# Convolution-tap staging through Pool, and the memory, state and tap transfers moved from the sync queue to the scalar queue

A Trainium2 kernel in raw Bass, reviewed for correctness before it was run.

## The reference

~~~python
import math
import jax, jax.numpy as jnp
from jax import lax
import numpy as np
D_MODEL = 1024
BATCH = 1
SEQ = 1024
DEPTH = 1
DEC_BATCH = 8
DEC_SEQ = 8
PAST_LEN = 8192
PAGE_SIZE = 128
D_MIX = D_MODEL
RG_WIDTH = D_MIX // 2
RG_HEADS = 8
RG_HEAD_DIM = RG_WIDTH // RG_HEADS
CONV_WIDTH = 4
RG_C = 8.0
GLA_WIDTH = D_MIX - RG_WIDTH
GLA_HEADS = 4
GLA_DV = GLA_WIDTH // GLA_HEADS
GLA_DK = GLA_DV // 2
GLA_KEY_WIDTH = GLA_HEADS * GLA_DK
GLA_GATE_RANK = 16
GLA_GATE_NORMALIZER = 16.0
GLA_CHUNK = 32
D_FF = 2816
N_MEM = 256
XA_HEADS = 4
XA_HEAD_DIM = D_MODEL // XA_HEADS
EPS = 1e-6
OFF_RG_X = 0
OFF_RG_Y = OFF_RG_X + RG_WIDTH
OFF_Q = OFF_RG_Y + RG_WIDTH
OFF_K = OFF_Q + GLA_KEY_WIDTH
OFF_V = OFF_K + GLA_KEY_WIDTH
OFF_G = OFF_V + GLA_WIDTH
OFF_A = OFF_G + GLA_WIDTH
D_IN = OFF_A + GLA_GATE_RANK
kernel_name = "hymba_rglru_gla_macaron_memxattn_step"
def rmsnorm(x, g):
    xf = x.astype(jnp.float32)
    xf = xf * lax.rsqrt(jnp.mean(xf * xf, axis=-1, keepdims=True) + EPS)
    return xf.astype(x.dtype) * g
def swiglu_ffn(x, g, w_gate, w_up, w_down):
    h = rmsnorm(x, g)
    return (jax.nn.silu(h @ w_gate) * (h @ w_up)) @ w_down
def causal_dwconv(xb, buf, w, b):
    T = xb.shape[1]
    xp = jnp.concatenate([buf, xb], axis=1)
    y = b + xp[:, 0:T] * w[0]
    for j in range(1, CONV_WIDTH):
        y = y + xp[:, j:j + T] * w[j]
    return y, xp[:, -(CONV_WIDTH - 1):]
def rglru(xc, h0, w_a, b_a, w_x, b_x, lam):
    B, T, _ = xc.shape
    xh = xc.reshape(B, T, RG_HEADS, RG_HEAD_DIM)
    r = jax.nn.sigmoid(jnp.einsum('bthi,hij->bthj', xh, w_a) + b_a).reshape(B, T, RG_WIDTH)
    i = jax.nn.sigmoid(jnp.einsum('bthi,hij->bthj', xh, w_x) + b_x).reshape(B, T, RG_WIDTH)
    log_a = -RG_C * jax.nn.softplus(-lam.astype(jnp.float32)) * r.astype(jnp.float32)
    a = jnp.exp(log_a)
    mult = jnp.sqrt(-jnp.expm1(2.0 * log_a))
    u = mult * (i * xc).astype(jnp.float32)
    u = u.at[:, 0].add(a[:, 0] * h0.astype(jnp.float32))
    def combine(lhs, rhs):
        return (lhs[0] * rhs[0], rhs[0] * lhs[1] + rhs[1])
    _, hs = lax.associative_scan(combine, (a, u), axis=1)
    return hs, hs[:, -1]
def gla_chunked(q, k, v, log_a, S0):
    B, T, H, DK = q.shape
    DV = v.shape[-1]
    C = math.gcd(T, GLA_CHUNK)
    n = T // C
    def to_chunks(t):
        return t.reshape(B, n, C, H, t.shape[-1]).swapaxes(0, 1)
    mask = jnp.tril(jnp.ones((C, C), dtype=bool))
    def step(S, inp):
        qc, kc, vc, lac = inp
        b = jnp.cumsum(lac, axis=1)
        b_last = b[:, -1]
        qt = qc * jnp.exp(b)
        kt = kc * jnp.exp(-b)
        attn = jnp.where(mask, jnp.einsum('bihk,bjhk->bhij', qt, kt), 0.0)
        o = jnp.einsum('bihk,bhkv->bihv', qt, S) + jnp.einsum('bhij,bjhv->bihv', attn, vc)
        kd = kc * jnp.exp(b_last[:, None] - b)
        S = jnp.exp(b_last)[..., None] * S + jnp.einsum('bjhk,bjhv->bhkv', kd, vc)
        return S, o
    S, o = lax.scan(step, S0, (to_chunks(q), to_chunks(k), to_chunks(v), to_chunks(log_a)))
    return o.swapaxes(0, 1).reshape(B, T, H, DV), S
def memory_kv(mem, mem_norm, w_ck, w_cv):
    B = mem.shape[0]
    m = rmsnorm(mem, mem_norm)
    k = (m @ w_ck).reshape(B, N_MEM, XA_HEADS, XA_HEAD_DIM)
    v = (m @ w_cv).reshape(B, N_MEM, XA_HEADS, XA_HEAD_DIM)
    return k, v
def cross_attend(x, mem_k, mem_v, g, w_cq, w_co):
    B, T, _ = x.shape
    q = (rmsnorm(x, g) @ w_cq).reshape(B, T, XA_HEADS, XA_HEAD_DIM)
    s = jnp.einsum('bthd,bmhd->bhtm', q, mem_k).astype(jnp.float32) * (XA_HEAD_DIM ** -0.5)
    pr = jax.nn.softmax(s, axis=-1).astype(mem_v.dtype)
    o = jnp.einsum('bhtm,bmhd->bthd', pr, mem_v).reshape(B, T, D_MODEL)
    return o @ w_co
def token_mixer(h, conv_buf, rg_h0, gla_S0, p):
    B, T, _ = h.shape
    pin = h @ p['w_in']
    xb = pin[..., OFF_RG_X:OFF_RG_Y]
    yb = pin[..., OFF_RG_Y:OFF_Q]
    q = pin[..., OFF_Q:OFF_K].reshape(B, T, GLA_HEADS, GLA_DK)
    k = pin[..., OFF_K:OFF_V].reshape(B, T, GLA_HEADS, GLA_DK)
    v = pin[..., OFF_V:OFF_G].reshape(B, T, GLA_HEADS, GLA_DV)
    g = pin[..., OFF_G:OFF_A]
    a_low = pin[..., OFF_A:D_IN]
    xc, new_conv = causal_dwconv(xb, conv_buf, p['conv_w'], p['conv_b'])
    hs, rg_h = rglru(xc, rg_h0, p['rg_w_a'], p['rg_b_a'], p['rg_w_x'], p['rg_b_x'], p['rg_lambda'])
    rg_out = rmsnorm(hs.astype(h.dtype) * jax.nn.gelu(yb), p['rg_out_norm'])
    z = (a_low @ p['gla_w_a2'] + p['gla_b_a2']).astype(jnp.float32)
    log_a = (jax.nn.log_sigmoid(z) / GLA_GATE_NORMALIZER).reshape(B, T, GLA_HEADS, GLA_DK)
    o, S = gla_chunked(q.astype(jnp.float32) * (GLA_DK ** -0.5), k.astype(jnp.float32),
                       v.astype(jnp.float32), log_a, gla_S0.astype(jnp.float32))
    gla_out = rmsnorm(o.astype(h.dtype), p['gla_out_norm']).reshape(B, T, GLA_WIDTH) * jax.nn.silu(g)
    out = jnp.concatenate([rg_out, gla_out], axis=-1) @ p['w_out']
    return out, new_conv, rg_h.astype(h.dtype), S.astype(h.dtype)
def decoder_layer(x, mem_k, mem_v, conv_buf, rg_h0, gla_S0, p):
    x = x + 0.5 * swiglu_ffn(x, p['ffn1_norm'], p['ffn1_w_gate'], p['ffn1_w_up'], p['ffn1_w_down'])
    mix, new_conv, new_h, new_S = token_mixer(rmsnorm(x, p['mix_norm']), conv_buf, rg_h0, gla_S0, p)
    x = x + mix
    x = x + cross_attend(x, mem_k, mem_v, p['xattn_norm'], p['w_cq'], p['w_co'])
    x = x + 0.5 * swiglu_ffn(x, p['ffn2_norm'], p['ffn2_w_gate'], p['ffn2_w_up'], p['ffn2_w_down'])
    return x, new_conv, new_h, new_S
def setup_inputs(seed: int = 0) -> dict:
    key = jax.random.key(seed)
    ks = iter(jax.random.split(key, 48))
    f32 = jnp.float32
    def nrm(shape, scale):
        return jax.random.normal(next(ks), shape, f32) * scale
    def gain(n):
        return 1.0 + nrm((n,), 0.02)
    u = jax.random.uniform(next(ks), (RG_WIDTH,), f32, 0.9, 0.999)
    rg_lambda = jnp.log(u) - jnp.log1p(-u)
    return {
        "x_prompt": nrm((BATCH, SEQ, D_MODEL), 1.0),
        "x_sample": nrm((DEC_BATCH, DEC_SEQ, D_MODEL), 1.0),
        "cache_mem_k": nrm((DEC_BATCH, N_MEM, XA_HEADS, XA_HEAD_DIM), 1.0),
        "cache_mem_v": nrm((DEC_BATCH, N_MEM, XA_HEADS, XA_HEAD_DIM), 1.0),
        "state_conv": nrm((DEC_BATCH, CONV_WIDTH - 1, RG_WIDTH), 1.0),
        "state_rglru": nrm((DEC_BATCH, RG_WIDTH), 0.5),
        "state_gla": nrm((DEC_BATCH, GLA_HEADS, GLA_DK, GLA_DV), 0.5),
        "mem_prompt": nrm((BATCH, N_MEM, D_MODEL), 1.0),
        "ffn1_norm": gain(D_MODEL),
        "ffn1_w_gate": nrm((D_MODEL, D_FF), D_MODEL ** -0.5),
        "ffn1_w_up": nrm((D_MODEL, D_FF), D_MODEL ** -0.5),
        "ffn1_w_down": nrm((D_FF, D_MODEL), D_FF ** -0.5),
        "mix_norm": gain(D_MODEL),
        "w_in": nrm((D_MODEL, D_IN), D_MODEL ** -0.5),
        "conv_w": nrm((CONV_WIDTH, RG_WIDTH), CONV_WIDTH ** -0.5),
        "conv_b": nrm((RG_WIDTH,), 0.01),
        "rg_w_a": nrm((RG_HEADS, RG_HEAD_DIM, RG_HEAD_DIM), RG_HEAD_DIM ** -0.5),
        "rg_b_a": nrm((RG_HEADS, RG_HEAD_DIM), 0.01),
        "rg_w_x": nrm((RG_HEADS, RG_HEAD_DIM, RG_HEAD_DIM), RG_HEAD_DIM ** -0.5),
        "rg_b_x": nrm((RG_HEADS, RG_HEAD_DIM), 0.01),
        "rg_lambda": rg_lambda,
        "rg_out_norm": gain(RG_WIDTH),
        "gla_w_a2": nrm((GLA_GATE_RANK, GLA_KEY_WIDTH), GLA_GATE_RANK ** -0.5),
        "gla_b_a2": nrm((GLA_KEY_WIDTH,), 0.01),
        "gla_out_norm": gain(GLA_DV),
        "w_out": nrm((D_MIX, D_MODEL), D_MIX ** -0.5),
        "xattn_norm": gain(D_MODEL),
        "mem_norm": gain(D_MODEL),
        "w_cq": nrm((D_MODEL, D_MODEL), D_MODEL ** -0.5),
        "w_ck": nrm((D_MODEL, D_MODEL), D_MODEL ** -0.5),
        "w_cv": nrm((D_MODEL, D_MODEL), D_MODEL ** -0.5),
        "w_co": nrm((D_MODEL, D_MODEL), D_MODEL ** -0.5),
        "ffn2_norm": gain(D_MODEL),
        "ffn2_w_gate": nrm((D_MODEL, D_FF), D_MODEL ** -0.5),
        "ffn2_w_up": nrm((D_MODEL, D_FF), D_MODEL ** -0.5),
        "ffn2_w_down": nrm((D_FF, D_MODEL), D_FF ** -0.5),
        "final_norm": gain(D_MODEL),
    }
def reference(x_prompt, x_sample, cache_mem_k, cache_mem_v, state_conv, state_rglru, state_gla,
              mem_prompt, ffn1_norm, ffn1_w_gate, ffn1_w_up, ffn1_w_down, mix_norm, w_in,
              conv_w, conv_b, rg_w_a, rg_b_a, rg_w_x, rg_b_x, rg_lambda, rg_out_norm,
              gla_w_a2, gla_b_a2, gla_out_norm, w_out, xattn_norm, mem_norm, w_cq, w_ck, w_cv,
              w_co, ffn2_norm, ffn2_w_gate, ffn2_w_up, ffn2_w_down, final_norm):
    p = dict(ffn1_norm=ffn1_norm, ffn1_w_gate=ffn1_w_gate, ffn1_w_up=ffn1_w_up,
             ffn1_w_down=ffn1_w_down, mix_norm=mix_norm, w_in=w_in, conv_w=conv_w,
             conv_b=conv_b, rg_w_a=rg_w_a, rg_b_a=rg_b_a, rg_w_x=rg_w_x, rg_b_x=rg_b_x,
             rg_lambda=rg_lambda, rg_out_norm=rg_out_norm, gla_w_a2=gla_w_a2,
             gla_b_a2=gla_b_a2, gla_out_norm=gla_out_norm, w_out=w_out,
             xattn_norm=xattn_norm, w_cq=w_cq, w_co=w_co, ffn2_norm=ffn2_norm,
             ffn2_w_gate=ffn2_w_gate, ffn2_w_up=ffn2_w_up, ffn2_w_down=ffn2_w_down)
    dt = x_prompt.dtype
    Bp = x_prompt.shape[0]
    mem_k_p, mem_v_p = memory_kv(mem_prompt, mem_norm, w_ck, w_cv)
    xp = x_prompt
    conv_p = jnp.zeros((Bp, CONV_WIDTH - 1, RG_WIDTH), dt)
    h_p = jnp.zeros((Bp, RG_WIDTH), dt)
    S_p = jnp.zeros((Bp, GLA_HEADS, GLA_DK, GLA_DV), dt)
    for _ in range(DEPTH):
        xp, conv_p, h_p, S_p = decoder_layer(xp, mem_k_p, mem_v_p, conv_p, h_p, S_p, p)
    y_prompt = rmsnorm(xp, final_norm)
    xs = x_sample
    conv_s, h_s, S_s = state_conv, state_rglru, state_gla
    for _ in range(DEPTH):
        xs, conv_s, h_s, S_s = decoder_layer(xs, cache_mem_k, cache_mem_v, conv_s, h_s, S_s, p)
    y_sample = rmsnorm(xs, final_norm)
    return (y_prompt, y_sample, mem_k_p, mem_v_p, conv_p, h_p, S_p, conv_s, h_s, S_s)
_drawn_inputs = setup_inputs
def setup_inputs(seed=0):
    import zlib
    import numpy as np
    out = dict(_drawn_inputs(seed))
    spreads = {}
    factors = {'ffn1_norm': 4.962,
     'rg_b_a': 8.0,
     'rg_b_x': 8.0,
     'rg_out_norm': 5.089,
     'gla_b_a2': 8.0,
     'gla_out_norm': 8.0,
     'xattn_norm': 8.0,
     'mem_norm': 3.099,
     'ffn2_norm': 8.0,
     'final_norm': 2.683}
    for name, (base, spread) in spreads.items():
        noise = np.random.default_rng([zlib.crc32(name.encode()), seed]).standard_normal(out[name].shape)
        drawn = base * np.exp(spread * noise) if base else spread * noise
        out[name] = __import__('jax').numpy.asarray(drawn.astype(out[name].dtype))
    for name, factor in factors.items():
        out[name] = (out[name] * factor).astype(out[name].dtype)
    return out
~~~

## The kernel before

This version passed the check below.

Parts that the change does not touch are left out, as marked.

~~~python
from contextlib import ExitStack
import concourse.bass as bass
from concourse import mybir
P = 128
D = 1024
KT = D // P
FF = 2816
FT = FF // P
SEQ, NSEQ, TS = 1024, 8, 8
SAMPLE = NSEQ * TS
TOK = SEQ + SAMPLE
MEM = 256
HEADS = 4
RANK = 16
CH = 32
EPS = 1e-6
OFFS = [0, 384, 768]
NS = [384, 384, 320]
NMAX = 384
NPROMPT = [384, 384, 256]
TT = NMAX // P
F32 = mybir.dt.float32
F32R = mybir.dt.float32r
ALU = mybir.AluOpType
ACT = mybir.ActivationFunctionType
AX = mybir.AxisListType
GAINS = {"ffn1": 0, "mix": 8, "mem": 16, "xan": 24, "ffn2": 32, "fin": 40}
V_RGO, V_GLO = 48, 52
V_CW, V_CB = 53, 69
V_BA, V_BX, V_LAM, V_BA2 = 73, 77, 81, 85
V_EPS = 87
NV = 88
C_ONES, C_ID, C_ROW, C_M32, C_M8, C_SCAN, C_SCAN2 = 0, 128, 256, 264, 392, 456, 840
NC_A = 256
NCONST = 1160
ITS = FT // 2
FFN_TILES = 6 * ITS
STAGE_TILES = {"rg": (0, 8), "gla": (8, 12), "out": (20, 8), "memk": (28, 8), "memv": (36, 8), "cq": (44, 8), "co": (52, 8)}
STAGES = [("rg", 0), ("gla", 0), ("rg", 1), ("out", 0), ("gla", 1), ("rg", 2), ("out", 1), ("gla", 2),
          ("memk", 0), ("memv", 0), ("out", 2), ("cq", 0), ("co", 0), ("cq", 1), ("co", 1), ("cq", 2), ("co", 2)]
FIRST = {}
# ... lines 42 to 45 left out
MIX_TILES = _t
RING = 4
# ... lines 48 to 53 left out
NORMS = {}
AFTER_XA = [("xan", 1), ("xan", 2), ("ffn2", 0)]
# ... lines 56 to 78 left out
TURN = {}
# ... lines 80 to 114 left out
for _n in range(3):
# ... lines 116 to 125 left out
    if _n == 2:
        _turn("st", "mem", 0, full=False)
    _gla_a(_n, 2)
    if _n < 2:
        _turn("st", "rgo", _n, full=False)
    else:
        _spread_turns("mem", 0)
    _gla_b(_n, 1)
    if _n < 2:
# ... lines 135 to 163 left out
def program(nc, a, out):
# ... lines 165 to 167 left out
    with ctx:
# ... lines 169 to 205 left out
        S, _ = at("S", [P, 8, 2, P], hole_hi)
# ... lines 207 to 222 left out
        B, q = at("B", [P, 2, NMAX], o)
        s0_b, _ = at("s0_b", [P, 2, 2, P], q)
        I, _ = at("I", [P, 4, NMAX], o + 4 * 4 * NMAX)
        o = o2
        mo_lo, o2 = at("mo_lo", [P, KT, NMAX], o, F32R)
        s0_a, _ = at("s0_a", [P, NSEQ - 2, 2, P], o)
        Z, q = at("Z", [P, 2, NMAX], o)
        E_, _ = at("E_", [P, 2, NMAX], q)
        T_, _ = at("T_", [P, 4, NMAX], o + 4 * 4 * NMAX)
# ... lines 232 to 234 left out
        conv_rows = o
        xbuf, o = at("xbuf", [P, 4, 3 + NMAX], o)
        xs, o = at("xs", [P, 4, NSEQ, 3 + TS], o)
        ybuf, o = at("ybuf", [P, 4, NMAX], o)
        kmem, o2 = at("kmem", [P, KT, MEM], conv_rows)
        memx, _ = at("memx", [P, KT, MEM], o2)
        vmem, o2 = at("vmem", [P, 2, D], o2)
        o = max(o, o2)
        behind_memory = o
        gg, o = at("gg", [P, 4, NMAX], o)
        vt, o = at("vt", [P, TT, 4 * P], o)
        w_al_hi, o = at("w_al_hi", [P, KT, RANK], o, F32R)
        w_al_lo, o = at("w_al_lo", [P, KT, RANK], o, F32R)
        w_a2, o = at("w_a2", [RANK, 2 * P], o)
        hcar, o = at("hcar", [P, 4, 1], o)
        h0, o = at("h0", [P, 4, NSEQ], o)
        h0a, o = at("h0a", [P, 4, NSEQ], o)
        hlast, o = at("hlast", [P, 4, 1 + NSEQ], o)
        temps = o
        xc, o = at("xc", [P, 4, NMAX], o)
        R, o = at("R", [P, 4, NMAX], o)
        o2 = temps
        kdt, o2 = at("kdt", [P, 4, 2 * P], o2)
        AT, o2 = at("AT", [P, 2, 4, P], o2)
        kd, o2 = at("kd", [P, 2, NMAX], o2)
        o = behind_memory
        kc, o = at("kc", [P, 3, 2 * D], o)
        mx, o = at("mx", [P, 2, 4, HEADS], o)
        ps = ctx.enter_context(nc.psum_tensor("ps", [P, 8, 512], F32))
        ones, ident = cst[:, C_ONES:C_ONES + P], cst[:, C_ID:C_ID + P]
        def mixc(c0, n):
            return cmix[:, c0 - NC_A:c0 - NC_A + n]
        def sem(name):
            return ctx.enter_context(nc.semaphore(name))
        raw_in = [sem(f"raw_in{k}") for k in range(6)]
        x_in = [sem(f"x_in{n}") for n in range(3)]
        const_in, mix_in, mem_in, state_in, s0_in = [sem(k) for k in ("const_in", "mix_in", "mem_in", "state_in", "s0_in")]
        kc_in = [sem(f"kc_in{k}") for k in range(3)]
        stored, states_stored, y_stored = sem("stored"), sem("states_stored"), sem("y_stored")
        w_hi, w_lo = sem("w_hi"), sem("w_lo")
        gu_done, silu_done, h_done, hhi_done, hid_done = [sem(k) for k in ("gu_done", "silu_done", "h_done", "hhi_done", "hid_done")]
        down_done, x_added = sem("down_done"), sem("x_added")
        tile_done, evicted = sem("tile_done"), sem("evicted")
        squared, summed, sq_used = sem("squared"), sem("summed"), sem("sq_used")
        diag_done, normed = sem("diag_done"), sem("normed")
        bank_full = [sem(f"bank_full{b}") for b in range(8)]
        bank_free = [sem(f"bank_free{b}") for b in range(8)]
        dve_chain, act_chain = sem("dve_chain"), sem("act_chain")
        lam_done, wal_done = sem("lam_done"), sem("wal_done")
        conv_done, mult_ready, rg_out = sem("conv_done"), sem("mult_ready"), sem("rg_out")
        decay_done, root_mult, y_done = sem("decay_done"), sem("root_mult"), sem("y_done")
        soft_done, eneg_done, edb_done, silug_done = [sem(k) for k in ("soft_done", "eneg_done", "edb_done", "silug_done")]
        b_out, db_out, qk_out = sem("b_out"), sem("db_out"), sem("qk_out")
        max_done, pr_done, ohi_done = sem("max_done"), sem("pr_done"), sem("ohi_done")
        qm_done, ss_done, sv_done = sem("qm_done"), sem("ss_done"), sem("sv_done")
        block = ctx.enter_context(nc.Block())
        def bank(*key):
            return ps[:, TURN[key][0], :]
        def fill_wait(eng, *key):
            b, used, _ = TURN[key]
            if used:
                eng.wait_ge(bank_free[b], used)
        def full_wait(eng, *key):
            b, _, filled = TURN[key]
            eng.wait_ge(bank_full[b], filled + 1)
# ... lines 300 to 306 left out
        def tokens(n):
            return slice(OFFS[n], OFFS[n] + NS[n])
        def s0(b):
            return s0_a[:, b] if b < NSEQ - 2 else s0_b[:, b - NSEQ + 2]
        def norm_source(kind, n, q):
            N = NORMS[kind, n].N
            if kind == "rgo":
                return I[:, :, 0:N]
            if kind == "glo":
                return osb[:, :, 0:N]
            return (memx if kind == "mem" else x)[:, 4 * q:4 * q + 4, slice(0, N) if kind == "mem" else tokens(n)]
        GATE_UP_STEPS = 6 * ITS
        DOWNS = 3 * KT * ITS
        def wait_source(eng, kind, n):
# ... lines 321 to 324 left out
            elif kind == "rgo":
                eng.wait_ge(rg_out, n + 1)
            elif kind == "glo":
                for t in range(TT):
                    for e in range(2):
                        read_wait(eng, "o", n, t, e)
            elif kind == "mem":
                eng.wait_ge(mem_in, 16)
            elif kind == "xan":
                eng.wait_ge(evicted, FIRST["out", n] + 8)
            elif kind == "ffn2":
                eng.wait_ge(evicted, FIRST["co", n] + 8)
            elif kind == "fin":
                eng.wait_ge(x_added, 2 * DOWNS - 3 * KT + KT * (n + 1))
# ... lines 339 to 343 left out
        def _(sp):
            def load_x(n):
                sp.dma_start(x[:, :, tokens(n)], a["x"].rearrange("(k p) t -> p k t", p=P)[:, :, tokens(n)]).then_inc(x_in[n], 16)
            load_x(0)
            sp.dma_start(cst[:, :], a["consts"][:, 0:NC_A]).then_inc(const_in, 16)
            sp.dma_start(vec[:, 0:NV], a["vectors"]).then_inc(const_in, 16)
            def ffn_loads(f, it, first):
                src = [a[f"ffn{f + 1}_{w}"] for w in ("gate", "up", "gate", "up", "down", "down")]
                for k in range(6):
                    if not first:
                        sp.wait_ge(w_lo, f * (FFN_TILES + MIX_TILES) + 6 * it + k - 5)
                    elif f and k < RING:
                        sp.wait_ge(w_lo, FFN_TILES + MIX_TILES - RING + k + 1)
                    elif f and k == RING:
                        sp.wait_ge(evicted, MIX_TILES)
                        sp.wait_ge(stored, 16 * 8)
                    elif k in (2, 4):
                        load_x(k // 2)
                    half = (0, 0, 1, 1, 0, 1)[k]
                    sp.dma_start(raw[:, k, :], src[k][bass.ds(2 * it + half, 1), :, :].rearrange("a p n -> p (a n)"))\
                      .then_inc(raw_in[k], 16)
            def cache_loads():
                for i in range(3, 2 * NSEQ):
                    if i - 3 < NSEQ - 1:
                        sp.wait_ge(ss_done, i - 2)
                    elif i - 3 == NSEQ - 1:
                        full_wait(sp, "sc", 2, 2, 1)
                    else:
                        sp.wait_ge(sv_done, i - 2 - NSEQ)
                    src = a["cache_k"][i, :, :] if i < NSEQ else a["cache_v"][i - NSEQ, :, :]
                    sp.dma_start(kc[:, i % 3, :], src).then_inc(kc_in[i % 3], 16)
            ffn_loads(0, 0, True)
            with sp.Fori(1, ITS) as it:
                ffn_loads(0, it, False)
            for t in range(MIX_TILES):
                if t == 4:
                    sp.wait_ge(down_done, DOWNS)
                    sp.dma_start(cmix[:, :], a["consts"][:, NC_A:NCONST]).then_inc(mix_in, 16)
                    sp.dma_start(bd[:, :, :], a["gates"]).then_inc(mix_in, 16)
                    sp.dma_start(w_a2[:, :], a["w_a2"]).then_inc(mix_in, 16)
                    sp.dma_start(h0[:, :, :], a["h0"]).then_inc(mix_in, 16)
                    sp.dma_start(R[:, 0, 0:KT * RANK], a["w_alow"]).then_inc(mix_in, 16)
                    for j in range(4):
                        sp.dma_start(xs[:, j, :, 0:3], a["conv0"][:, j, :, :]).then_inc(state_in, 16)
                if t == FIRST["memk", 0] + 3:
                    sp.wait_ge(rg_out, 3)
                    sp.dma_start(memx[:, :, :], a["mem"].rearrange("(k p) t -> p k t", p=P)).then_inc(mem_in, 16)
                    sp.dma_start(out["conv_p"], xbuf[:, :, NPROMPT[2]:NPROMPT[2] + 3]).then_inc(stored, 16)
                    for j in range(4):
                        sp.dma_start(out["conv_s"][:, j, :, :], xs[:, j, :, TS:TS + 3]).then_inc(stored, 16)
                    sp.dma_start(out["h"], hlast[:, :, :]).then_inc(stored, 16)
                    sp.wait_ge(qk_out, 3)
                    sp.dma_start(s0_a[:, :, :, :], a["s0"][:, 0:NSEQ - 2]).then_inc(s0_in, 16)
                    sp.dma_start(s0_b[:, :, :, :], a["s0"][:, NSEQ - 2:NSEQ]).then_inc(s0_in, 16)
                if t == FIRST["co", 2] + 6:
                    cache_loads()
                stage = max((s for s in STAGES if FIRST[s] <= t), key=lambda s: FIRST[s])
                row = STAGE_TILES[stage[0]][0] + t - FIRST[stage]
                sp.wait_ge(w_lo, FFN_TILES + t - RING + 1 if t >= RING else FFN_TILES - 6 + t + 1)
                sp.dma_start(raw[:, t % RING, :], a["mix_tiles"][row, :, :]).then_inc(raw_in[t % RING], 16)
                if t == FIRST["memk", 0] + 7:
                    for b in range(NSEQ):
                        read_wait(sp, "kvs", b)
                    read_wait(sp, "kv", 2, 1, 3)
                    sp.dma_start(out["s_s"][:, 0:NSEQ - 2], s0_a[:, :, :, :]).then_inc(states_stored, 16)
                    sp.dma_start(out["s_s"][:, NSEQ - 2:NSEQ], s0_b[:, :, :, :]).then_inc(states_stored, 16)
                    sp.dma_start(out["s_p"], S[:, (SEQ // CH) % 8, :, :]).then_inc(states_stored, 16)
                if t == FIRST["out", 2] + 3:
                    sp.wait_ge(evicted, FIRST["memv", 0] + 8)
                    sp.dma_start(out["mem_k"], kmem[:, :, :]).then_inc(stored, 16)
                    sp.dma_start(out["mem_v"], vmem[:, :, :]).then_inc(stored, 16)
                if t == FIRST["cq", 2]:
                    for i in range(3):
# ... lines 417 to 427 left out
                    sp.dma_start(out["y"].rearrange("(k p) t -> p k t", p=P)[:, 4 * h:4 * h + 4, tokens(n)], yb[:, 4 * h:4 * h + 4, tokens(n)])\
                      .then_inc(y_stored, 16)
            sp.wait_ge(y_stored, 16 * 6)
        @block.gpsimd
        def _(pool):
            def low(slot_, count):
                pool.wait_ge(w_hi, count)
                nc.gpsimd.tensor_tensor(w_lo_sb[:, slot_, :], raw[:, slot_, :], w_hi_sb[:, slot_, :].bitcast(F32), ALU.subtract)\
                  .then_inc(w_lo, 1)
            with pool.Fori(0, ITS) as it:
                for k in range(6):
                    low(k, 6 * it + k + 1)
            for k in range(3):
                low(k, FFN_TILES + k + 1)
            pool.wait_ge(w_lo, FFN_TILES + MIX_TILES)
            with pool.Fori(0, ITS) as it:
                for k in range(6):
                    low(k, FFN_TILES + MIX_TILES + 6 * it + k + 1)
        @block.scalar
        def _(act):
            chain = [0]
            def link(ins):
                chain[0] += 1
                ins.then_inc(act_chain, 1)
                act.wait_ge(act_chain, chain[0])
            def prep(slot_, uses):
                act.wait_ge(raw_in[slot_], 16 * uses)
                nc.scalar.activation(w_hi_sb[:, slot_, :], raw[:, slot_, :], ACT.Copy).then_inc(w_hi, 1)
            mix_uses = MIX_TILES // RING
            def ffn_prep(f, it, k):
                before = f * (ITS + (mix_uses if k < RING else 0))
# ... lines 459 to 488 left out
            def ffn(f):
                kinds = (("ffn1", "mix"), ("ffn2", "fin"))[f]
                def step(q0, s, first):
# ... lines 492 to 495 left out
                    N = NS[n]
# ... lines 497 to 550 left out
            for t in range(8):
                mix_prep(FIRST["rg", 0] + t + 3)
                if t == 4:
                    act.wait_ge(mix_in, 16 * 5)
# ... lines 555 to 558 left out
            def rg_act(n, j):
                N = NS[n]
# ... lines 561 to 584 left out
            def gla_act(n):
                N = NS[n]
# ... lines 587 to 591 left out
            def gla_exp(n):
                N = NS[n]
# ... lines 594 to 598 left out
            def gla_gate(n):
                N = NS[n]
                act.wait_ge(evicted, FIRST["gla", n] + 12)
                nc.scalar.activation(gg[:, :, 0:N], gg[:, :, 0:N], ACT.Silu).then_inc(silug_done, 1)
            def gla_keys(n, t):
                w = min(P, NS[n] - t * P)
                full_wait(act, "kdt", n, t)
                mask = mixc(C_ROW + (0 if w == P else 4), 4)
                for c in range(4):
                    ins = nc.scalar.activation(kdt[0:w, c, :], bank("kdt", n, t)[0:w, 0:2 * P], ACT.Copy, scale=mask[0:w, c:c + 1])
                release(ins, "kdt", n, t)
            def gla_outs(n, t):
                w = min(P, NS[n] - t * P)
                for e in range(2):
                    full_wait(act, "o", n, t, e)
                    ins = nc.scalar.activation(osb[:, e:4:2, t * P:t * P + w],
                                               bank("o", n, t, e)[:, 0:2 * P].rearrange("p (a i) -> p a i", a=2)[:, :, 0:w], ACT.Copy)
                    release(ins, "o", n, t, e)
            for n in range(3):
                for j in range(12):
                    mix_prep(FIRST["gla", n] + j + 3)
                    if j == 3 and n < 2:
                        norm_squares("mix", n + 1, (0,))
                    if j != 5:
                        rg_act(n, j)
                    if j == 4:
                        rg_act(n, 5)
                        gla_act(n)
                    if j == 7:
                        gla_exp(n)
                    if j == 8 and n < 2:
                        norm_squares("mix", n + 1, (1,))
                if n < 2:
                    norm_root("mix", n + 1)
                gla_keys(n, 0)
                gla_keys(n, 1)
                gla_gate(n)
                if n < 2:
                    tile = FIRST["rg", n + 1] + 3
                    mix_prep(tile)
                    gla_outs(n, 0)
                    norm_squares("rgo", n)
                    mix_prep(tile + 1)
                    gla_keys(n, 2)
                    mix_prep(tile + 2)
                    gla_outs(n, 1)
                    norm_root("rgo", n)
                    mix_prep(tile + 3)
                    gla_outs(n, 2)
                    mix_prep(tile + 4)
                    norm_squares("glo", n)
# ... lines 650 to 653 left out
                else:
                    tile = FIRST["memk", 0] + 3
                    mix_prep(tile)
                    norm_squares("mem", 0, (0,))
                    gla_outs(n, 0)
                    norm_squares("mem", 0, (1,))
                    gla_keys(n, 2)
                    norm_root("mem", 0)
                    gla_outs(n, 1)
                    mix_prep(tile + 1)
# ... lines 664 to 683 left out
            def softmax(n, t):
                w = P if NPROMPT[n] > t * P else SAMPLE
                i = TT * n + t
                act.wait_ge(max_done, i + 1)
# ... lines 688 to 694 left out
            def probs_copy(n, t):
                w = P if NPROMPT[n] > t * P else SAMPLE
                for q in range(2):
                    full_wait(act, "pt", n, t, q)
# ... lines 699 to 701 left out
            def out_hi(n, t):
                w = P if NPROMPT[n] > t * P else SAMPLE
                if w == P:
                    for q in range(2):
# ... lines 706 to 743 left out
        def _(dve):
# ... lines 745 to 775 left out
            def norm_rows(kind, n, between=None):
                p = NORMS[kind, n]
                N = p.N
# ... lines 779 to 822 left out
            def norm_wait_free(kind, n):
                if kind == "mix" and n == 0:
                    dve.wait_ge(gu_done, GATE_UP_STEPS)
                if kind == "mix" and n:
                    dve.wait_ge(tile_done, FIRST["gla", n - 1] + 12)
                if kind == "mem":
                    dve.wait_ge(tile_done, FIRST["gla", 2] + 12)
                if kind == "rgo" and n == 2:
# ... lines 831 to 842 left out
            def ffn(f):
                G, X, Q = f * GATE_UP_STEPS, f * DOWNS, 3 * KT
                kinds = (("ffn1", "mix"), ("ffn2", "fin"))[f]
                def body(it, first, last=False):
                    q0 = 6 * it
                    for s in range(6):
                        ft, n = ffn_step(first, s)
                        N = NS[n]
# ... lines 851 to 905 left out
            def evict(kind, n, j):
                t = FIRST[kind, n] + j
                N = NS[n]
# ... lines 909 to 911 left out
                src = ps[:, t % RING, 0:N]
                if kind == "rg":
                    if j < 4:
                        np_ = NPROMPT[n]
                        if n == 2:
                            nc.vector.tensor_copy(xs[:, j, :, 3:3 + TS], ps[:, t % RING, np_:N].rearrange("p (b t) -> p b t", t=TS))
                        ins = nc.vector.tensor_copy(xbuf[:, j, 3:3 + np_], ps[:, t % RING, 0:np_])
                    else:
                        ins = nc.vector.tensor_copy(ybuf[:, j - 4, 0:N], src)
                elif kind == "gla":
                    dst = qk[:, j - 4, 0:N] if j < 8 else gg[:, j - 8, 0:N]
                    ins = nc.vector.tensor_copy(dst, src)
                elif kind == "memk":
                    ins = nc.vector.tensor_copy(kmem[:, j, :], ps[:, t % RING, 0:MEM])
                elif kind == "cq":
                    ins = nc.vector.tensor_copy(qa[:, j, 0:N], src)
                else:
                    ins = nc.vector.tensor_tensor(x[:, j, tokens(n)], x[:, j, tokens(n)], src, ALU.add)
                ins.then_inc(evicted, 1)
            def evict_values(n):
                t = FIRST["gla", n]
                dve.wait_ge(tile_done, t + 4)
                for i in range(TT):
                    w = min(P, NS[n] - i * P)
                    if w < P:
                        nc.vector.memset(vt[w:P, i, :], 0.0)
                    ins = nc.vector.tensor_copy(vt[0:w, i, :], ps[0:w, i, :])
                ins.then_inc(evicted, 4)
            def rg_conv(n):
                np_, N = NPROMPT[n], NS[n]
                dve.wait_ge(evicted, FIRST["rg", n] + 4)
                if n == 2:
                    dve.wait_ge(state_in, 16 * 4)
                for tap in range(4):
                    for j in range(4):
                        w = vec[:, V_CW + 4 * tap + j:V_CW + 4 * tap + j + 1]
                        parts = [(xc[:, j, 0:np_], xbuf[:, j, tap:tap + np_])]
                        if n == 2:
                            parts.append((xc[:, j, np_:N].rearrange("p (b t) -> p b t", t=TS), xs[:, j, :, tap:tap + TS]))
                        for dst, src in parts:
                            if tap == 0:
                                ins = nc.vector.tensor_scalar(dst, src, w, vec[:, V_CB + j:V_CB + j + 1], ALU.mult, ALU.add)
                            else:
                                ins = nc.vector.scalar_tensor_tensor(out=dst, in0=src, scalar=w, in1=dst, op0=ALU.mult, op1=ALU.add)
                    if tap < 3:
                        link(ins)
                ins.then_inc(conv_done, 1)
                if n < 2:
                    dve.wait_ge(conv_done, n + 1)
                    link(nc.vector.tensor_copy(xbuf[:, :, 0:3], xbuf[:, :, np_:np_ + 3]))
            def rg_vec(n, j):
                N, np_ = NS[n], NPROMPT[n]
                if j == 7:
                    dve.wait_ge(decay_done, n + 1)
# ... lines 966 to 969 left out
                if j == 9:
                    dve.wait_ge(root_mult, n + 1)
                    link(nc.vector.tensor_tensor(I[:, :, 0:N], I[:, :, 0:N], T_[:, :, 0:N], ALU.mult))
                    if n == 2:
                        starts_a = R[:, :, np_:N].rearrange("p j (b t) -> p j b t", t=TS)[:, :, :, 0]
                        starts_u = I[:, :, np_:N].rearrange("p j (b t) -> p j b t", t=TS)[:, :, :, 0]
                        link(nc.vector.tensor_tensor(h0a[:, :, :], starts_a, h0[:, :, :], ALU.mult))
                        link(nc.vector.tensor_tensor(starts_u, starts_u, h0a[:, :, :], ALU.add))
# ... lines 978 to 984 left out
                    else:
                        nc.vector.tensor_copy(hlast[:, :, 0:1], xc[:, :, np_ - 1:np_])
                        nc.vector.tensor_copy(hlast[:, :, 1:], xc[:, :, np_ + TS - 1:N:TS])
                if j == 10:
                    dve.wait_ge(y_done, n + 1)
                    nc.vector.tensor_tensor(I[:, :, 0:N], xc[:, :, 0:N], ybuf[:, :, 0:N], ALU.mult).then_inc(rg_out, 1)
            def low_rank(n):
                N = NS[n]
# ... lines 993 to 995 left out
            def z_vec(n):
                N = NS[n]
# ... lines 998 to 1001 left out
            def gla_cumsum(n):
                N, np_ = NS[n], NPROMPT[n]
                dve.wait_ge(soft_done, n + 1)
                link(nc.vector.scalar_tensor_tensor(out=Z[:, :, 0:N], in0=Z[:, :, 0:N], scalar=0.0, in1=E_[:, :, 0:N],
# ... lines 1006 to 1010 left out
                dve.wait_ge(b_out, n + 1)
                for lo, hi, c in [(0, np_, CH)] + ([(np_, N, TS)] if n == 2 else []):
                    for j in range(2):
                        bb = B[:, j, lo:hi].rearrange("p (b t) -> p b t", t=c)
# ... lines 1015 to 1017 left out
            def gla_scaled(n):
                N = NS[n]
                dve.wait_ge(edb_done, n + 1)
                dve.wait_ge(rg_out, n + 1)
                dve.wait_ge(evicted, FIRST["gla", n] + 8)
                link(nc.vector.tensor_tensor(kd[:, :, 0:N], qk[:, 2:4, 0:N], Z[:, :, 0:N], ALU.mult))
                nc.vector.tensor_tensor(qk[:, 2:4, 0:N], qk[:, 2:4, 0:N], E_[:, :, 0:N], ALU.mult)
                nc.vector.scalar_tensor_tensor(out=qk[:, 0:2, 0:N], in0=qk[:, 0:2, 0:N], scalar=0.125, in1=B[:, :, 0:N],
                                               op0=ALU.mult, op1=ALU.mult).then_inc(qk_out, 1)
            def gla_scores(n, t):
                i = TT * n + t
                prompt = NPROMPT[n] > t * P
                w = P if prompt else SAMPLE
                mask = (mixc(C_M32, P) if prompt else mixc(C_M8, SAMPLE))[0:w, :].rearrange("p (a i) -> p a i", a=1).to_broadcast([w, 2, w])
# ... lines 1032 to 1057 left out
            def gla_sample_states(lo, hi):
                for b in range(lo, hi):
                    full_wait(dve, "kvs", b)
                    for p in range(2):
                        for e in range(2):
                            rows = slice(64 * e, 64 * e + 64)
                            col = NPROMPT[2] + TS * b + TS - 1
                            ins = nc.vector.scalar_tensor_tensor(
                                out=s0(b)[rows, p, :], in0=s0(b)[rows, p, :], scalar=B[rows, p, col:col + 1],
                                in1=bank("kvs", b)[rows, (2 * p + e) * P:(2 * p + e + 1) * P], op0=ALU.mult, op1=ALU.add)
                    release(ins, "kvs", b)
            def gla_tile(n, t):
                gla_scores(n, t)
                if NPROMPT[n] > t * P:
                    gla_states(n, t)
            dve.wait_ge(down_done, DOWNS)
            nc.vector.memset(S[:, 0, :, :], 0.0)
            link(nc.vector.memset(xbuf[:, :, 0:3], 0.0))
            dve.wait_ge(lam_done, 1)
            nc.vector.tensor_scalar(rgc[:, 2, :], rgc[:, 1, :], 1.0, None, ALU.add).then_inc(lam_done, 1)
            for j in range(8):
                evict("rg", 0, j)
            dve.wait_ge(wal_done, 1)
            nc.vector.tensor_tensor(w_al_lo[:, :, :], R[:, 0, 0:KT * RANK].rearrange("p (k r) -> p k r", k=KT),
# ... lines 1082 to 1095 left out
            for n in range(3):
# ... lines 1097 to 1112 left out
                if n < 2:
# ... lines 1114 to 1118 left out
                    gla_states(n, 1, 2)
                    evict("rg", n + 1, 0)
                    norm_sum("rgo", n, 0)
                    gla_tile(n, 2)
                    evict("rg", n + 1, 1)
                    norm_head("rgo", n, ())
                    evict("rg", n + 1, 2)
                    norm_rows("rgo", n)
                    evict("rg", n + 1, 3)
                    evict("rg", n + 1, 4)
                    norm_head("glo", n)
                    evict("rg", n + 1, 5)
                    norm_rows("glo", n)
                    evict("rg", n + 1, 6)
                    evict("rg", n + 1, 7)
                    rg_conv(n + 1)
                else:
                    norm_sum("mem", 0, 0)
                    gla_tile(n, 1)
                    norm_head("mem", 0, (1,))
                    gla_tile(n, 2)
                    norm_wait_free("mem", 0)
                    norm_rows("mem", 0)
                    dve.wait_ge(stored, 16 * 6)
                    evict("memk", 0, 0)
                    evict("memk", 0, 1)
                    gla_sample_states(0, 4)
                    evict("memk", 0, 2)
                    gla_sample_states(4, NSEQ)
                    evict("memk", 0, 3)
                    norm_sum("rgo", n, 0)
                    evict("memk", 0, 4)
                    norm_head("rgo", n, ())
                    norm_wait_free("rgo", n)
                    norm_rows("rgo", n)
                    for j in range(5, 8):
                        evict("memk", 0, j)
                    norm_head("glo", n)
                    norm_rows("glo", n)
                    for half in range(2):
# ... lines 1159 to 1162 left out
                        for i in range(2):
                            ins = nc.vector.tensor_copy(vmem[:, i, 512 * half:512 * half + 512], ps[:, i, :])
                        ins.then_inc(evicted, 4)
                    norm_sum("xan", 0, 0)
                for j in range(8 if n < 2 else 4):
                    evict("out", n, j)
            def row_max(n, t):
                w = P if NPROMPT[n] > t * P else SAMPLE
                i = TT * n + t
                for q in range(2):
# ... lines 1173 to 1177 left out
            def normalise(n, t):
                w = P if NPROMPT[n] > t * P else SAMPLE
                i = TT * n + t
                for q in range(2):
# ... lines 1182 to 1186 left out
            def out_lo(n, t):
                w = P if NPROMPT[n] > t * P else SAMPLE
                m = 4 if w == P else 8
                for q in range(2 if w == P else 1):
# ... lines 1191 to 1196 left out
            def sample_probs():
# ... lines 1198 to 1200 left out
                for b in range(NSEQ):
                    if b >= 2:
                        dve.wait_ge(sv_done, b - 1)
                        link(nc.vector.memset(qm[:, b % 2, :, TS * (b - 2):TS * (b - 1)], 0.0))
                    c = slice(TS * b, TS * b + TS)
                    nc.vector.tensor_copy(qm[:, b % 2, :, c], pt[(3 * TT - 1) % 2][:, :, c]).then_inc(qm_done, 1)
            def sample_queries(lo, hi):
                if lo == 0:
                    dve.wait_ge(evicted, FIRST["cq", 2] + 8)
                    link(nc.vector.memset(qm[:, :, :, :], 0.0))
                for b in range(lo, hi):
                    if b >= 2:
                        dve.wait_ge(ss_done, b - 1)
                        link(nc.vector.memset(qm[:, b % 2, :, TS * (b - 2):TS * (b - 1)], 0.0))
                    c = NPROMPT[2] + TS * b
                    nc.vector.tensor_copy(qm[:, b % 2, :, TS * b:TS * b + TS], qa[:, :, c:c + TS]).then_inc(qm_done, 1)
            norm_head("xan", 0, (1,))
            norm_wait_free("xan", 0)
# ... lines 1219 to 1221 left out
            for n in range(3):
# ... lines 1223 to 1243 left out
                for j in range(8):
                    evict("co", n, j)
                    if n == 2 and j == 4:
                        norm_sum("ffn2", 1, 0)
            dve.wait_ge(evicted, MIX_TILES)
            ffn(1)
            norm_head("fin", 1, ())
# ... lines 1251 to 1254 left out
        def _(pe):
# ... lines 1256 to 1275 left out
            def norm_spread(kind, n):
                p = NORMS[kind, n]
                if kind == "mix" and n:
                    pe.wait_ge(evicted, FIRST["gla", n - 1] + 12)
                for g in range(p.groups):
                    fill_wait(pe, "rb", kind, n, g)
# ... lines 1282 to 1291 left out
            def ffn(f):
                kinds = (("ffn1", "mix"), ("ffn2", "fin"))[f]
                T0 = f * (FFN_TILES + MIX_TILES)
                G, X, Q = f * GATE_UP_STEPS, f * DOWNS, 3 * KT
# ... lines 1296 to 1344 left out
            def tile(t, k4, hi, lo, N, norm_of=None):
                pe.wait_ge(w_lo, t + FFN_TILES + 1)
                if not (isinstance(t, int) and t < 4):
                    pe.wait_ge(evicted, t - 3)
                for k in range(KT):
                    if norm_of and k in (0, 4):
# ... lines 1351 to 1363 left out
            def token_tiles(first, hi, lo, N):
                pe.wait_ge(evicted, first)
                for k4 in range(4):
                    pe.wait_ge(w_lo, FFN_TILES + first + k4 + 1)
# ... lines 1368 to 1377 left out
            def gates(n):
                N = NS[n]
# ... lines 1380 to 1383 left out
            def low_rank(n):
                N = NS[n]
# ... lines 1386 to 1392 left out
            def decay_logits(n):
                N = NS[n]
# ... lines 1395 to 1398 left out
            def gla_a(n, t):
# ... lines 1400 to 1402 left out
                if t == 0:
                    pe.wait_ge(qk_out, n + 1)
                fill_wait(pe, "kdt", n, t)
                for p in range(2):
# ... lines 1407 to 1423 left out
            def gla_b(n, t):
# ... lines 1425 to 1427 left out
                for e in range(2):
# ... lines 1429 to 1433 left out
                    else:
                        pe.wait_ge(s0_in, 32)
                    dst = bank("o", n, t, e)
                    for p in range(2):
# ... lines 1438 to 1464 left out
            for n in range(3):
# ... lines 1466 to 1478 left out
                if n == 2:
                    pe.wait_ge(evicted, FIRST["gla", 2] + 12)
                    norm_stats("mem", 0, (0,))
                gla_b(n, 0)
# ... lines 1483 to 1533 left out
            def scores(n, t):
                i = TT * n + t
                if t == 0:
                    pe.wait_ge(evicted, FIRST["cq", n] + 8)
                for q in range(2):
                    fill_wait(pe, "sc", n, t, q)
# ... lines 1540 to 1614 left out
            for n in range(3):
# ... lines 1616 to 1642 left out
                else:
                    tiles(FIRST["co", n], 2, mo_hi, mo_lo, NS[n])
            pe.wait_ge(evicted, MIX_TILES)
            ffn(1)
            norm("fin", 1)
            norm("fin", 2)
_OUTS = {"y": (D, TOK), "mem_k": (P, KT, MEM), "mem_v": (P, 2, D), "conv_p": (P, 4, 3), "h": (P, 4, 1 + NSEQ), "s_p": (P, 2, P),
         "conv_s": (P, 4, NSEQ, 3), "s_s": (P, NSEQ, 2, P)}
def kernel(**inputs):
# ... lines 1652 to 1708 left out
    for name, v in given.items():
        arrays[f"in_{name}"] = np.ascontiguousarray(v)
        a[name] = nc.dram_tensor(f"in_{name}", v.shape, mybir.dt.from_np(v.dtype), kind="ExternalInput").ap()
    for name, shape in _OUTS.items():
        out[name] = nc.dram_tensor(f"out_{name}", shape, F32, kind="ExternalOutput").ap()
# ... lines 1714 to 1725 left out
~~~

## The change

The sample convolution taps were loaded and stored with four strided DMAs each way, made of 12-byte runs. The loads of `memx` and the sample states, and the stores of the taps and `hlast`, move to the scalar queue, so that the sync queue no longer stalls its weight stream on `rg_out` and `qk_out`. The counts on `stored` and `state_in` are cut to match the smaller number of DMAs.

~~~diff
--- before.py
+++ after.py
@@ -249,8 +249,10 @@
         hcar, o = at("hcar", [P, 4, 1], o)
         h0, o = at("h0", [P, 4, NSEQ], o)
         h0a, o = at("h0a", [P, 4, NSEQ], o)
         hlast, o = at("hlast", [P, 4, 1 + NSEQ], o)
+        taps_s, o = at("taps_s", [P, 4, NSEQ, 3], o)
+        taps_p, o = at("taps_p", [P, 4, 3], o)
         temps = o
         xc, o = at("xc", [P, 4, NMAX], o)
         R, o = at("R", [P, 4, NMAX], o)
         o2 = temps
@@ -280,8 +282,9 @@
         bank_full = [sem(f"bank_full{b}") for b in range(8)]
         bank_free = [sem(f"bank_free{b}") for b in range(8)]
         dve_chain, act_chain = sem("dve_chain"), sem("act_chain")
         lam_done, wal_done = sem("lam_done"), sem("wal_done")
+        taps_in, taps_out = sem("taps_in"), sem("taps_out")
         conv_done, mult_ready, rg_out = sem("conv_done"), sem("mult_ready"), sem("rg_out")
         decay_done, root_mult, y_done = sem("decay_done"), sem("root_mult"), sem("y_done")
         soft_done, eneg_done, edb_done, silug_done = [sem(k) for k in ("soft_done", "eneg_done", "edb_done", "silug_done")]
         b_out, db_out, qk_out = sem("b_out"), sem("db_out"), sem("qk_out")
@@ -355,9 +358,9 @@
                     elif f and k < RING:
                         sp.wait_ge(w_lo, FFN_TILES + MIX_TILES - RING + k + 1)
                     elif f and k == RING:
                         sp.wait_ge(evicted, MIX_TILES)
-                        sp.wait_ge(stored, 16 * 8)
+                        sp.wait_ge(stored, 16 * 5)
                     elif k in (2, 4):
                         load_x(k // 2)
                     half = (0, 0, 1, 1, 0, 1)[k]
                     sp.dma_start(raw[:, k, :], src[k][bass.ds(2 * it + half, 1), :, :].rearrange("a p n -> p (a n)"))\
@@ -382,20 +385,9 @@
                     sp.dma_start(bd[:, :, :], a["gates"]).then_inc(mix_in, 16)
                     sp.dma_start(w_a2[:, :], a["w_a2"]).then_inc(mix_in, 16)
                     sp.dma_start(h0[:, :, :], a["h0"]).then_inc(mix_in, 16)
                     sp.dma_start(R[:, 0, 0:KT * RANK], a["w_alow"]).then_inc(mix_in, 16)
-                    for j in range(4):
-                        sp.dma_start(xs[:, j, :, 0:3], a["conv0"][:, j, :, :]).then_inc(state_in, 16)
-                if t == FIRST["memk", 0] + 3:
-                    sp.wait_ge(rg_out, 3)
-                    sp.dma_start(memx[:, :, :], a["mem"].rearrange("(k p) t -> p k t", p=P)).then_inc(mem_in, 16)
-                    sp.dma_start(out["conv_p"], xbuf[:, :, NPROMPT[2]:NPROMPT[2] + 3]).then_inc(stored, 16)
-                    for j in range(4):
-                        sp.dma_start(out["conv_s"][:, j, :, :], xs[:, j, :, TS:TS + 3]).then_inc(stored, 16)
-                    sp.dma_start(out["h"], hlast[:, :, :]).then_inc(stored, 16)
-                    sp.wait_ge(qk_out, 3)
-                    sp.dma_start(s0_a[:, :, :, :], a["s0"][:, 0:NSEQ - 2]).then_inc(s0_in, 16)
-                    sp.dma_start(s0_b[:, :, :, :], a["s0"][:, NSEQ - 2:NSEQ]).then_inc(s0_in, 16)
+                    sp.dma_start(taps_s[:, :, :, :], a["conv0"]).then_inc(state_in, 16)
                 if t == FIRST["co", 2] + 6:
                     cache_loads()
                 stage = max((s for s in STAGES if FIRST[s] <= t), key=lambda s: FIRST[s])
                 row = STAGE_TILES[stage[0]][0] + t - FIRST[stage]
@@ -439,8 +431,14 @@
                     low(k, 6 * it + k + 1)
             for k in range(3):
                 low(k, FFN_TILES + k + 1)
             pool.wait_ge(w_lo, FFN_TILES + MIX_TILES)
+            pool.wait_ge(state_in, 16)
+            nc.gpsimd.tensor_copy(xs[:, :, :, 0:3], taps_s[:, :, :, :]).then_inc(taps_in, 1)
+            pool.wait_ge(taps_in, 1)
+            pool.wait_ge(evicted, FIRST["rg", 2] + 4)
+            nc.gpsimd.tensor_copy(taps_s[:, :, :, :], xs[:, :, :, TS:TS + 3]).then_inc(taps_out, 1)
+            nc.gpsimd.tensor_copy(taps_p[:, :, :], xbuf[:, :, NPROMPT[2]:NPROMPT[2] + 3]).then_inc(taps_out, 1)
             with pool.Fori(0, ITS) as it:
                 for k in range(6):
                     low(k, FFN_TILES + MIX_TILES + 6 * it + k + 1)
         @block.scalar
@@ -613,8 +611,18 @@
                     full_wait(act, "o", n, t, e)
                     ins = nc.scalar.activation(osb[:, e:4:2, t * P:t * P + w],
                                                bank("o", n, t, e)[:, 0:2 * P].rearrange("p (a i) -> p a i", a=2)[:, :, 0:w], ACT.Copy)
                     release(ins, "o", n, t, e)
+            def states():
+                act.wait_ge(rg_out, 3)
+                act.wait_ge(taps_out, 2)
+                act.dma_start(memx[:, :, :], a["mem"].rearrange("(k p) t -> p k t", p=P)).then_inc(mem_in, 16)
+                act.wait_ge(qk_out, 3)
+                act.dma_start(s0_a[:, :, :, :], a["s0"][:, 0:NSEQ - 2]).then_inc(s0_in, 16)
+                act.dma_start(s0_b[:, :, :, :], a["s0"][:, NSEQ - 2:NSEQ]).then_inc(s0_in, 16)
+                act.dma_start(out["conv_p"], taps_p[:, :, :]).then_inc(stored, 16)
+                act.dma_start(out["conv_s"], taps_s[:, :, :, :]).then_inc(stored, 16)
+                act.dma_start(out["h"], hlast[:, :, :]).then_inc(stored, 16)
             for n in range(3):
                 for j in range(12):
                     mix_prep(FIRST["gla", n] + j + 3)
                     if j == 3 and n < 2:
@@ -630,8 +638,10 @@
                         norm_squares("mix", n + 1, (1,))
                 if n < 2:
                     norm_root("mix", n + 1)
                 gla_keys(n, 0)
+                if n == 2:
+                    states()
                 gla_keys(n, 1)
                 gla_gate(n)
                 if n < 2:
                     tile = FIRST["rg", n + 1] + 3
@@ -940,9 +950,9 @@
             def rg_conv(n):
                 np_, N = NPROMPT[n], NS[n]
                 dve.wait_ge(evicted, FIRST["rg", n] + 4)
                 if n == 2:
-                    dve.wait_ge(state_in, 16 * 4)
+                    dve.wait_ge(taps_in, 1)
                 for tap in range(4):
                     for j in range(4):
                         w = vec[:, V_CW + 4 * tap + j:V_CW + 4 * tap + j + 1]
                         parts = [(xc[:, j, 0:np_], xbuf[:, j, tap:tap + np_])]
@@ -1138,9 +1148,9 @@
                     norm_head("mem", 0, (1,))
                     gla_tile(n, 2)
                     norm_wait_free("mem", 0)
                     norm_rows("mem", 0)
-                    dve.wait_ge(stored, 16 * 6)
+                    dve.wait_ge(stored, 16 * 3)
                     evict("memk", 0, 0)
                     evict("memk", 0, 1)
                     gla_sample_states(0, 4)
                     evict("memk", 0, 2)
~~~

## The check

The check is the build for the chip, then a run in the instruction-level simulator with its race detector on. The run must end, and the outputs must be finite and agree with the reference within bounds. The ways it can end:

A. it passes
B. a data race: two accesses to the same memory (SBUF, PSUM or DRAM) that nothing orders, a PSUM bank conflict among them
C. a semaphore race: a wait that different increments can meet, or an increment or clear that is not ordered with a wait and can change what the wait sees
D. deadlock or hang: instructions wait on each other for ever, whether the build finds the cycle, the simulator stops, or the run times out
E. NaN or inf turns up in an output or on the way
F. wrong values: finite, but they differ from the reference by more than the check allows
G. a read of memory that was never written or still holds another tile's data, or an access out of bounds
H. the build refuses the kernel: no space, an operand or instruction that the hardware rules do not allow, or a check of the builder such as low-precision accumulation
I. the chip stops the program with an error

## The review, before the run

**Stage numbers.** From `STAGES` and `STAGE_TILES`, the first tiles are rg0 0, gla0 8, rg1 20, out0 28, gla1 36, rg2 48, out1 56, gla2 64, memk 76, memv 84, out2 92, cq0 100, and co2 140. `MIX_TILES` is therefore 148. `FFN_TILES` is 6·11 = 66.

**Pool order (least trusted).** The Pool stream is short and fully visible. It runs 66 lows, then three more for mix tiles 0 to 2, then `pool.wait_ge(w_lo, FFN_TILES + MIX_TILES)`, which means `w_lo >= 214`. That wait parks Pool until every mix weight tile is split, because another engine makes the lows of tiles 3 to 147. The new copies, including the only increment of `taps_in`, stand after this wait.

**Who needs `taps_in`.** DVE executes `dve.wait_ge(taps_in, 1)` in `rg_conv(2)`. That call comes from the n = 1 trip, right after `evict("rg", n + 1, 7)`. At that point `evicted` has counted tiles 0 to 55, so it is 56.

- DVE is in order, so it evicts nothing more until the wait passes.
- PE's `tile` waits `pe.wait_ge(evicted, t - 3)`, so no tile past 59 starts.
- The weight ring has four slots and the sync queue loads tile t only at `w_lo >= FFN_TILES + t - RING + 1`. Tiles past about 63 cannot be split while PE still owns their slots, so `w_lo` stays near 66 + 64 = 130.
- If DVE makes the lows, they stop with DVE. If ACT has a part, its later `mix_prep` calls sit behind `rg_act(2, j)`, which needs the convolved `xc`.

The cycle is closed. Pool needs `w_lo` at 214, which needs tiles through co2. Those need `rg_conv(2)`, which needs `taps_in`, which Pool gives only after 214. The old code waited on `state_in`, which the sync queue's DMA raised independently of Pool. No other increment of `taps_in` exists.

A second copy of the same cycle stands behind it. ACT's `states()` waits `taps_out` at 2 before it loads `memx`, and `taps_out` also comes from Pool after 214. PE and DVE need `memx` for memk, long before tile 147.

**Other points checked.**
- `state_in`: one DMA gives 16 and Pool waits 16.
- `stored`: three stores on ACT, then `mem_k` and `mem_v` on sync, give 5·16 = 80. The waits of 16·3 and 16·5 match. The sync stores follow the memv evictions, which come after DVE's wait, so the count of 48 cannot be met by the wrong DMAs.
- `taps_s` reuse: the second copy overwrites it after `pool.wait_ge(taps_in, 1)`, so the first read is complete.
- `xs` and `xbuf` reads wait for `FIRST["rg", 2] + 4` = 52 evictions, which covers the four tap tiles. The next `memk` eviction over this space waits for `stored`, whose stores follow `taps_out`.
- `taps_s` lies inside the later `kc` range, but the cache loads come after the stores have been waited for.
- `hlast` and `memx`: ACT waits `rg_out` at 3. `s0_a` and `s0_b`: it waits `qk_out` at 3, as before.
- Space: the tiles add 384 + 48 = 432 bytes per partition ahead of `xc` and `R`. The hidden allocator could object, but this is small.
- Shapes agree: `[P, 4, 8, 3]` against `xs[:, :, :, 0:3]`, and `[P, 4, 3]` for the prompt taps. Pool touches only SBUF. The Trainium skill's DMA page allows plain DMAs from ACT as HWDGE.
- Before the stall the only new activity is one load of `taps_s` after `down_done`, which nothing else touches then. A race or wrong value has no earlier chance to show.

Chances: A 3, B 2, C 1, D 89, E 0, F 1, G 1, H 3, I 0.

Forecast: D.

## The result

The version deadlocked.

~~~text
DeadlockException: Deadlock detected!
simulate(): machine quiescent with 17 timeline(s) still parked — deadlock:
  core 0 I-1233: parked on SemWait { wait: SyncWait { sync_type: semaphore, id: 129, ant_name: Some("tile_done"), wait_mode: sem_ge_imm, wait_value: Some(60), wait_reg: None }, receive_overhead_ns: 4 }
  core 0 I-311: parked on SemWait { wait: SyncWait { sync_type: semaphore, id: 121, ant_name: Some("w_lo"), wait_mode: sem_ge_imm, wait_value: Some(126), wait_reg: None }, receive_overhead_ns: 0 }
  core 0 I-3236: parked on SemWait { wait: SyncWait { sync_type: semaphore, id: 156, ant_name: Some("taps_in"), wait_mode: sem_ge_imm, wait_value: Some(1), wait_reg: None }, receive_overhead_ns: 7 }
  core 0 I-3237: parked on DeviceAcquire { device: Engine { engine: DVE, component: WAIT_STAGE }, role: OTHER, parts: DeviceParts { mask: 65535, mode: 0 } }
  core 0 I-3238: parked on DeviceAcquire { device: Engine { engine: DVE, component: WAIT_STAGE }, role: OTHER, parts: DeviceParts { mask: 65535, mode: 0 } }
  core 0 I-3239: parked on DeviceAcquire { device: Engine { engine: DVE, component: WAIT_STAGE }, role: OTHER, parts: DeviceParts { mask: 65535, mode: 0 } }
  core 0 I-3240: parked on DeviceAcquire { device: Engine { engine: DVE, component: WAIT_STAGE }, role: OTHER, parts: DeviceParts { mask: 65535, mode: 0 } }
  core 0 I-3241: parked on DeviceAcquire { device: Engine { engine: DVE, component: WAIT_STAGE }, role: OTHER, parts: DeviceParts { mask: 65535, mode: 0 } }
  core 0 I-3242: parked on DeviceAcquire { device: Engine { engine: DVE, component: WAIT_STAGE }, role: OTHER, parts: DeviceParts { mask: 65535, mode: 0 } }
  core 0 I-3243: parked on DeviceAcquire { device: Engine { engine: DVE, component: WAIT_STAGE }, role: OTHER, parts: DeviceParts { mask: 65535, mode: 0 } }
  core 0 I-3245: parked on DeviceAcquire { device: Engine { engine: DVE, component: WAIT_STAGE }, role: OTHER, parts: DeviceParts { mask: 65535, mode: 0 } }
  core 0 I-3249: parked on DeviceAcquire { device: Engine { engine: DVE, component: ISSUE_QUEUE }, role: OTHER, parts: DeviceParts { mask: 65535, mode: 0 } }
  core 0 I-636: parked on SemWait { wait: SyncWait { sync_type: semaphore, id: 121, ant_name: Some("w_lo"), wait_mode: sem_ge_imm, wait_value: Some(214), wait_reg: None }, receive_overhead_ns: 8 }
  core 0 I-8251: parked on SemWait { wait: SyncWait { sync_type: semaphore, id: 121, ant_name: Some("w_lo"), wait_mode: sem_ge_reg, wait_value: None, wait_reg: Some("PE_tmp_8247") }, receive_overhead_ns: 12 
~~~

## The repair

A later version passed the same check. Against the failing version:

~~~diff
--- before.py
+++ after.py
@@ -425,25 +425,25 @@
             def low(slot_, count):
                 pool.wait_ge(w_hi, count)
                 nc.gpsimd.tensor_tensor(w_lo_sb[:, slot_, :], raw[:, slot_, :], w_hi_sb[:, slot_, :].bitcast(F32), ALU.subtract)\
                   .then_inc(w_lo, 1)
             with pool.Fori(0, ITS) as it:
                 for k in range(6):
                     low(k, 6 * it + k + 1)
             for k in range(3):
                 low(k, FFN_TILES + k + 1)
-            pool.wait_ge(w_lo, FFN_TILES + MIX_TILES)
             pool.wait_ge(state_in, 16)
             nc.gpsimd.tensor_copy(xs[:, :, :, 0:3], taps_s[:, :, :, :]).then_inc(taps_in, 1)
             pool.wait_ge(taps_in, 1)
             pool.wait_ge(evicted, FIRST["rg", 2] + 4)
             nc.gpsimd.tensor_copy(taps_s[:, :, :, :], xs[:, :, :, TS:TS + 3]).then_inc(taps_out, 1)
             nc.gpsimd.tensor_copy(taps_p[:, :, :], xbuf[:, :, NPROMPT[2]:NPROMPT[2] + 3]).then_inc(taps_out, 1)
+            pool.wait_ge(w_lo, FFN_TILES + MIX_TILES)
             with pool.Fori(0, ITS) as it:
                 for k in range(6):
                     low(k, FFN_TILES + MIX_TILES + 6 * it + k + 1)
         @block.scalar
         def _(act):
             chain = [0]
             def link(ins):
                 chain[0] += 1
                 ins.then_inc(act_chain, 1)
~~~

## Which parts matter

Each of these was run through the same check:

- only the part of the repair at lines 434 to 434 (from `pool.wait_ge(w_lo, FFN_TILES + MIX_TILES)`) of the failing version: failed with a semaphore race ("SemaphoreRace: Pool (I-651) increments semaphore 121:w_lo from 214 to 215 and is not ordered after SP (I-527)'s wait for it >= 212, which can be met by DVE (I-4192) (incremented it to 212) and also by this update: on hardware the wait may pass after either.")
- only the part of the repair at lines 441 to 441 (from `with pool.Fori(0, ITS) as it:`) of the failing version: deadlocked, as before

## Why

**The fault.** In the failing version, Pool's stream reads in this order:

- three lows for mix tiles 0 to 2;
- `pool.wait_ge(w_lo, FFN_TILES + MIX_TILES)`;
- the new copy, which ends in `.then_inc(taps_in, 1)`.

That wait is for 66 + 148 = 214, meaning every mix weight tile is split. The copy is the only increment of `taps_in`.

**The cycle, in code order.** In its n = 1 trip, DVE runs `evict("rg", n + 1, 7)` and then `rg_conv(n + 1)`, which is `rg_conv(2)`. There it meets `dve.wait_ge(taps_in, 1)`.

Pool, the holder, would raise `taps_in` only after its own wait for `w_lo` at 214. At least one of the missing increments of `w_lo` comes from a DVE instruction behind the parked wait. The semaphore-race run names DVE (I-4192) as the one that took `w_lo` to 212, and DVE's parked wait is I-3236. So DVE waits for Pool's copy, and Pool waits for DVE's later lows.

**The message.**

- I-3236 is DVE's `taps_in` wait. The DVE instructions listed after it are queued behind it.
- I-636, `w_lo` at 214, is Pool's wait.
- I-311, `w_lo` at 126, is the sync queue. `FFN_TILES + t - RING + 1` gives 66 + 63 − 4 + 1 = 126, so it is about to load mix tile 63 and the low of tile 59 is missing. Its wait for tile 62 was for 125 and has passed, so `w_lo` stands at 125.
- I-8251 is PE in `tile`, waiting on `w_lo` with its count in a register whose value is not printed.
- I-1233 wants `tile_done` at 60, so tile 59 is unfinished. It is most likely the scalar engine preparing a later tile, but its line is left out.

**The repair.** It is one move made of two edits, and the partial runs show that both are needed.

- Adding the wait after the copies while keeping it before them still deadlocks, because `taps_in` still stands behind the early wait.
- Removing the early wait without adding the later one gets past the cycle, since `w_lo` reaches 214. It then fails with a semaphore race: Pool takes `w_lo` to 215 unordered with the sync queue's wait for 212. That wait is `FFN_TILES + MIX_TILES - RING + k + 1` at k = 1. As the code reads, Pool's first low of the second FFN would then be held only by `w_hi`, so it could supply a count that belongs to a mix tile.

With the wait after the copies, Pool needs only `state_in` at 16, once its 69 lows are done, before it raises `taps_in`. For the second copies it needs `evicted` at 48 + 4 = 52. DVE reaches that before `rg_conv(2)`, since the eight rg tiles of n = 2 bring `evicted` to 56. The wait for 214 still guards the loop of the second FFN, so this cures the cycle rather than hiding it.

The move also frees `taps_out`, which `states()` needs at 2 before it loads `memx`. The failing run stopped before that second cycle could show.

**Not involved.** The `stored` counts, the single `state_in` DMA, the staging tiles and the transfers on the scalar queue are unchanged in the version that passed.

**Not settled.** The evidence does not print PE's register count or show the line behind I-1233.

## On a chip

Yes, it would hang: the semaphore waits form a closed cycle, so no timing lets them pass and the run would end in a timeout. This rests on the code's waits and on the Trainium skill's "Debugging Trainium Hangs", which lists unsatisfiable semaphore waits as a usual cause of kernel hangs; no chip run is shown.

## The review in hindsight

The review was right. The deciding step was to read Pool's stream in order and note that the wait for `w_lo >= 214` "parks Pool until every mix weight tile is split", with the only `taps_in` increment behind it, and then to place `rg_conv(2)` at the n = 1 trip with `evicted` at 56.

One number was loose. The review said "`w_lo` stays near 66 + 64 = 130", but the sync queue was parked on 126, so `w_lo` never passed 125. The bound came from the ring and `evicted` alone. It left out that DVE's own lows stop with DVE, although the next sentence of the review raised that case. The forecast did not depend on it.

The second cycle, through `taps_out` and `states()`, was argued from the code. The run stopped too early to show it.

## What to carry to other kernels

When work is inserted into an engine's stream, list every wait already standing before the insertion point. Ask whether any of them depends on the consumer of the new work: an idle engine may be parked on a count that only the end of the phase completes. When such a wait is moved to break a cycle, find out what it also protects; here deleting it outright exposed a semaphore race, so it had to be kept further down, before the loop it guards.
